# A change to a kernel

A Trainium2 kernel in Tile for eight cores. Each change is traced through the code before it is run; then its result is given, and at the end why.

## The inputs

From the reference program:

~~~python
D_MODEL = 1024
BATCH = 1
SEQ = 1024
DEPTH = 1
D_MIX = D_MODEL
RWKV_WIDTH = D_MIX // 2
RWKV_HEAD = 64
RWKV_HEADS = RWKV_WIDTH // RWKV_HEAD
GMLP_WIDTH = D_MIX - RWKV_WIDTH
GMLP_GROUPS = 8
GMLP_GROUP_DIM = GMLP_WIDTH // GMLP_GROUPS
CHUNK = 128
DECAY_LORA = 64
AAA_LORA = 64
GATE_LORA = 128
D_FF = 2816
RMS_EPS = 1e-6
GN_EPS = 64e-5
LN_EPS = 1e-5
FFN_RES_SCALE = 0.5
D_SHIFT = 3 * RWKV_WIDTH + DECAY_LORA + AAA_LORA + GATE_LORA
D_IN = D_SHIFT + 2 * GMLP_WIDTH
kernel_name = "hymba_rwkv7_gmlp_macaron"
_first_inputs = setup_float32
_narrow_inputs = setup_float32
~~~

The reference program's inputs, by name, type and shape, before any split over the cores:

~~~text
x: bfloat16 [1, 1024, 1024]
ffn1_norm: bfloat16 [1, 1024]
ffn1_w1: bfloat16 [1, 1024, 2816]
ffn1_w3: bfloat16 [1, 1024, 2816]
ffn1_w2: bfloat16 [1, 2816, 1024]
mix_norm: bfloat16 [1, 1024]
w_in: bfloat16 [1, 1024, 2816]
mu_shift: bfloat16 [1, 1792]
w0: bfloat16 [1, 512]
w_lora_up: bfloat16 [1, 64, 512]
a0: bfloat16 [1, 512]
a_lora_up: bfloat16 [1, 64, 512]
g_lora_up: bfloat16 [1, 128, 512]
k_k: bfloat16 [1, 512]
k_a: bfloat16 [1, 512]
r_k: bfloat16 [1, 8, 64]
gn_w: bfloat16 [1, 512]
gn_b: bfloat16 [1, 512]
sgu_ln_g: bfloat16 [1, 512]
sgu_ln_b: bfloat16 [1, 512]
sgu_w: bfloat16 [1, 8, 128, 128]
sgu_b: bfloat16 [1, 8, 128]
w_out: bfloat16 [1, 1024, 1024]
ffn2_norm: bfloat16 [1, 1024]
ffn2_w1: bfloat16 [1, 1024, 2816]
ffn2_w3: bfloat16 [1, 1024, 2816]
ffn2_w2: bfloat16 [1, 2816, 1024]
final_norm: bfloat16 [1024]
~~~

## The kernel

This version passes the check below. Parts that the changes do not touch are left out, as marked.

~~~python
from concourse import mybir
import concourse.bass as bass
import concourse.tile as tile
from concourse.replica_groups import get_cc_xor_peer_info
BF = mybir.dt.bfloat16
F32 = mybir.dt.float32
U16 = mybir.dt.uint16
ACT = mybir.ActivationFunctionType
ALU = mybir.AluOpType
AX = mybir.AxisListType.X
M8 = ("core_a", "core_b", "hbm")
GROUPS = [list(range(8))]
KAPPA = -0.6065306597126334
# ... lines 14 to 19 stand in the diff
        "ffn2_w1": (None, None, M8),
        "ffn2_w3": (None, None, M8),
        "ffn2_w2": (None, M8, None),
        "w0": (None, M8),
        "w_lora_up": (None, None, M8),
        "a0": (None, M8),
        "a_lora_up": (None, None, M8),
        "g_lora_up": (None, None, M8),
        "k_k": (None, M8),
        "k_a": (None, M8),
        "r_k": (None, M8, None),
        "gn_w": (None, M8),
        "gn_b": (None, M8),
    }
def bc(ap, n):
    return ap.unsqueeze(1).broadcast_to([ap.shape[0], n, ap.shape[1]])
def bl(ap, n):
    return ap.unsqueeze(2).broadcast_to([ap.shape[0], ap.shape[1], n])
def kernel(tc, ins, outs):
    nc = tc.nc
    V, S, G, T, D = nc.vector, nc.scalar, nc.gpsimd, nc.tensor, nc.sync
    pid = D.partition_id()
    from contextlib import ExitStack, contextmanager
    with ExitStack() as es:
        cp = es.enter_context(tc.sbuf_pool(name="const", bufs=1))
        wp = es.enter_context(tc.sbuf_pool(name="wts", bufs=1))
        ap = es.enter_context(tc.sbuf_pool(name="acts", bufs=1))
        pp = es.enter_context(tc.psum_pool(name="ps", bufs=8))
# ... lines 48 to 90 stand in the diff
        for a in range(0, 8, 2):
            D.dma_start(out=win[:, a:a + 2, :], in_=wsrc[:, a:a + 2, 0:1792])
        wba = wp.tile([128, 8, 672], BF, name="wba")
        hv = cp.tile([128, 10, 64], BF, name="hv")
        W0, A0, KK, KA, RK, GW, GB, MU = 0, 1, 2, 3, 4, 5, 6, 7
        for i, nm in enumerate(("w0", "a0", "k_k", "k_a", "r_k", "gn_w", "gn_b")):
            s = ins[nm][0] if nm == "r_k" else ins[nm]
            D.dma_start(out=hv[:, i, :], in_=s[0:1, :].broadcast_to([128, 64]))
        mus = ins["mu_shift"][0:1, 0:1536].rearrange("o (i h j) -> o i h j", i=3, h=8)
        for i in range(3):
            D.dma_start(out=hv[:, MU + i, :], in_=mus[:, i, bass.ds(pid, 1), :].rearrange("o h j -> o (h j)").broadcast_to([128, 64]))
        mul = cp.tile([128, 2], BF, name="mul")
        with nc.allow_non_contiguous_dma(reason="small"):
            D.dma_start(out=mul[:], in_=ins["mu_shift"][0, 1536:1792].rearrange("(k p) -> p k", p=128))
        wup = cp.tile([128, 128], BF, name="wup")
        G.memset(wup[:], 0.0)
        D.dma_start(out=wup[0:64, 0:64], in_=ins["w_lora_up"][0])
        D.dma_start(out=wup[64:128, 64:128], in_=ins["a_lora_up"][0])
        gup = cp.tile([128, 64], BF, name="gup")
        D.dma_start(out=gup[:], in_=ins["g_lora_up"][0])
        D.dma_start(out=wba[:], in_=wsrc[:, :, 1792:2464])
        wout = wp.tile([128, 8, 1024], BF, name="wout", tag="wout")
        n2g = cp.tile([128, 1024], BF, name="n2g")
        fng = cp.tile([128, 1024], BF, name="fng")
        def late_loads(after):
            for i in (D.dma_start(out=wout[:], in_=ins["w_out"][0].rearrange("(k p) f -> p k f", p=128)),
                      D.dma_start(out=n2g[:], in_=ins["ffn2_norm"][0:1, :].broadcast_to([128, 1024])),
                      D.dma_start(out=fng[:], in_=ins["final_norm"][:].unsqueeze(0).broadcast_to([128, 1024]))):
                tc.add_manual_dep(i.ins, after, SYNC, reason="after the exchanges")
        lng = cp.tile([128, 512], BF, name="lng")
        D.dma_start(out=lng[:], in_=ins["sgu_ln_g"][0:1, :].broadcast_to([128, 512]))
        lnb = cp.tile([128, 512], BF, name="lnb")
        D.dma_start(out=lnb[:], in_=ins["sgu_ln_b"][0:1, :].broadcast_to([128, 512]))
        wsg = ap.tile([128, 8, 128], BF, name="wsg")
        D.dma_start(out=wsg[:], in_=ins["sgu_w"][0].rearrange("g t s -> t g s"))
# ... lines 126 to 305 stand in the diff
        act_set(LNEXP)
        def reduce_recv(q, res):
            b = bank()
            cw = PIECES[q][1]
            rows = res + [recv[q][:, r, :] for r in range(8)]
            for i, rr_ in enumerate(rows):
                T.matmul(b[:, 0:cw], lhsT=idn[:], rhs=rr_, start=i == 0, stop=i == len(rows) - 1)
            return b
        def normed(src, pieces, gain, out, keep=None):
            ss = ap.tile([128, len(pieces)], F32, name="ss2", tag=f"ss2{len(pieces)}", bufs=2)
            xg = ap.tile([128, 1024], F32, name="xg", tag="xg")
            for q, (co, cw) in enumerate(pieces):
                jk = ap.tile([128, 1024], BF, name="junk", tag="junk", bufs=2)
                S.activation(jk[:, 0:cw], src[q], ACT.Square, scale=1.0 / 32, accum_out=ss[:, q:q + 1])
                V.tensor_tensor(xg[:, co:co + cw], src[q], gain[:, co:co + cw], ALU.mult)
            s1 = ap.tile([128, 1], F32, name="s1", tag="s1", bufs=2)
            V.tensor_reduce(s1[:], ss[:], AX, ALU.add)
            rs = rms_scale(s1[:], 1)
            if keep is not None:
                co, cw = pieces[-1]
                V.tensor_copy(keep[:, co:co + cw], src[-1])
            V.tensor_scalar(out[0], xg[:, 0:512], rs[:, 0:1], None, ALU.mult)
            S.activation(out[1], xg[:, 512:1024], ACT.Copy, scale=rs[:, 0:1])
# ... lines 329 to 338 stand in the diff
        def rms_late(get, pieces, gain, h, hT_, keep):
            n = len(pieces)
            ss = ap.tile([128, n], F32, name="ss2", tag=f"ss2{n}", bufs=2)
            prev = None
            last = n - 1
            bs = {}
            def gained(q):
                co, cw = pieces[q]
                V.tensor_tensor(h[:, co:co + cw], src[q], gain[:, co:co + cw], ALU.mult)
                jk = ap.tile([128, 1024], BF, name="junk", tag="junk", bufs=2)
                S.activation(jk[:, 0:cw], src[q], ACT.Square, scale=1.0 / 32, accum_out=ss[:, q:q + 1])
            def turned(q):
                co, cw = pieces[q]
                b = bank(BF)
                for k in range(co // 128, (co + cw) // 128):
                    T.transpose(b[:, k * 128 - co:(k + 1) * 128 - co], h[:, k * 128:(k + 1) * 128], idn[:])
                o, i = hT_[:, co // 128:(co + cw) // 128, :], b[:, 0:cw].rearrange("p (k t) -> p k t", t=128)
                V.tensor_copy(o, i) if q == last else S.copy(o, i)
            src = [None] * n
            for q in range(n):
                src[q] = get(q)
                gained(q)
                if q:
                    turned(q - 1)
            turned(last)
            s1 = ap.tile([128, 1], F32, name="s1", tag="s1", bufs=2)
            V.tensor_reduce(s1[:], ss[:], AX, ALU.add)
            rs = rms_scale(s1[:], 1)
            rp = ap.tile([128, 2], BF, name="rp", tag="rp", bufs=2)
            V.tensor_copy(rp[:, 0:1], rs[:])
            V.tensor_tensor(rp[:, 1:2], rs[:], rp[:, 0:1], ALU.subtract)
            def kept():
                for q, (co, cw) in enumerate(pieces):
                    V.tensor_copy(keep[:, co:co + cw], src[q])
            return rs, rp, kept
        with tc.manual_schedule(engines={ET.PE, ET.Activation, ET.DVE}):
            def x1b(q):
                co, cw = PIECES[q]
                return reduce_recv(q, [xo[:, co:co + cw]])[:, 0:cw]
            rs2, rp2, kept1 = rms_late(x1b, PIECES, mixg, h2, h2T, x1)
        def two_terms(x, name, after=None):
# ... lines 380 to 382 left out
            if after is not None:
                tc.add_manual_dep(i.ins, after, SYNC, reason="after the exchanges")
            G.tensor_tensor(lo_[:], x[:], hi[:], ALU.subtract)
            return hi, lo_
        onesr = cp.tile([128, 128], BF, name="onesr")
        G.memset(onesr[:], 1.0)
        def tri(name, conds, val=1.0):
            t = cp.tile([128, 128], BF, name=name)
            G.memset(t[:], val)
            for cs, ct, b0 in conds:
                sel(t[:], [[ct, 128]], cs, b0, ALU.is_ge, 0.0)
# ... lines 394 to 398 left out
        l_in = cp.tile([128, 128], BF, name="l_in")
        G.tensor_tensor(l_in[:], c_in[:], half[:], ALU.subtract)
        l_ex = cp.tile([128, 128], BF, name="l_ex")
        G.tensor_tensor(l_ex[:], c_ex[:], half[:], ALU.subtract)
        hones = cp.tile([128, 2], BF, name="hones")
        G.tensor_copy(hones[:, 0:1], half[:, 0:1])
        G.tensor_tensor(hones[:, 1:2], onesr[:, 0:1], half[:, 0:1], ALU.subtract)
        dsh = cp.tile([128, 128], BF, name="dsh")
        G.memset(dsh[:], 0.0)
        sel(dsh[:], [[-1, 128]], 1, 1, ALU.not_equal, 1.0)
        sel(dsh[:], [[-1, 128]], 1, 0, ALU.not_equal, -1.0)
        esh = cp.tile([128, 128], BF, name="esh")
        G.memset(esh[:], 0.0)
        sel(esh[:], [[1, 128]], 1, -127, ALU.not_equal, 1.0)
        sel(esh[:], [[0, 128]], 1, -127, ALU.is_ge, 0.0)
        mk2 = cp.tile([128, 2, 128], BF, name="mk2")
# ... lines 415 to 417 left out
        for b in (1, 2, 4, 8, 16, 32, 64):
            n = 64 // b
            m = cp.tile([128, n, b], BF, name=f"lev{b}")
            G.memset(m[:], 1.0)
            sel(m[:], [[-2 * b, n], [0, b]], 1, -b, ALU.is_ge, 0.0)
            sel(m[:], [[2 * b, n], [0, b]], -1, 2 * b - 1, ALU.is_ge, 0.0)
# ... lines 424 to 426 left out
            m = cp.tile([128, n, b], BF, name=f"levT{b}")
            G.memset(m[:], 1.0)
            sel(m[:], [[-2 * b, n], [0, b]], 1, 0, ALU.is_ge, 0.0)
            sel(m[:], [[2 * b, n], [0, b]], -1, b - 1, ALU.is_ge, 0.0)
# ... lines 431 to 434 left out
        aup = cp.tile([128, 2, 64], BF, name="aup")
        dmu = cp.tile([128, 2, 128], BF, name="dmu")
        dmi = cp.tile([128, 2, 128], BF, name="dmi")
        muf = cp.tile([128, 2], F32, name="muf")
        G.tensor_copy(muf[:], mul[:])
        muc = cp.tile([128, 2], F32, name="muc")
        G.tensor_scalar(muc[:], muf[:], -1.0, 1.0, ALU.mult, ALU.add)
        for j in range(2):
            G.tensor_scalar(dmu[:, j, :], idn[:], muf[:, j:j + 1], None, ALU.mult)
            G.tensor_scalar(dmi[:, j, :], idn[:], muc[:, j:j + 1], None, ALU.mult)
        for i, mm_ in enumerate((muc, muf)):
            G.tensor_scalar(aup[64:128, i, :], wup[64:128, 64:128], mm_[64:128, 0:1], None, ALU.mult)
        wsT = cp.tile([128, 8, 128], BF, name="wsT")
        def spatial():
            wsb = bank(BF)
            for g in range(8):
                T.transpose(wsb[:, g * 128:(g + 1) * 128], wsg[:, g, :], idn[:])
            S.copy(wsT[:].rearrange("p g t -> p (g t)"), wsb[:])
            G.tensor_tensor(wsT[:], wsT[:], bc(c_in[:], 8), ALU.mult)
        g8 = cp.tile([8, 8, 64], BF, name="g8")
        G.memset(g8[:], 1.0)
        sel(g8[:], [[-1, 8], [0, 64]], 1, 0, ALU.is_equal, 0.0)
        def to_T(src, nk, name):
            dst = ap.tile([128, nk, 128], BF, name=name)
            h = nk // 2
            for e in range(2):
                b = bank(BF)
                for k in range(h):
                    T.transpose(b[:, k * 128:(k + 1) * 128], src[:, (e * h + k) * 128:(e * h + k + 1) * 128], idn[:])
# ... lines 464 to 479 left out
        for z in (zall[0][:], zall[1][:, 0:4, :]):
            tc.add_manual_dep(G.memset(z.bitcast(F32), 0.0).ins, mark["cast"], SYNC, reason="after the sends")
# ... lines 482 to 502 left out
        R = [St(), St()]
        for g in range(2):
            R[g].g, R[g].c0 = g, 4 * g
        r0, r1 = R
        A = St()
        def ex_bcast(cc, q, out, in_, **kw):
            inc = cc.remote_dma_broadcast_einops(out, in_, remote_sem=cc.sems[q], **kw)
            cc.wait_inc(cc.sems[q], inc, acquire=[out])
# ... lines 511 to 532 left out
        def decay_lora(g):
# ... lines 534 to 536 left out
            R[g].thp = ap.tile([128, 512], BF, name="thp", tag=f"hT0_{g}")
# ... lines 538 to 559 left out
        A.x = {}
# ... lines 561 to 569 left out
        def t(shape, dt, name, bufs=2):
# ... lines 571 to 602 left out
        def k2_t1():
            A.t1 = ap.tile([128, 8, 64], F32, name="t1", tag="gv")
# ... lines 605 to 797 left out
        A.pm = ap.tile([128, 3, 8, 64], BF, name="pm")
        A.rkv = ap.tile([128, 3, 8, 64], BF, name="rkv")
        A.nkk = ap.tile([128, 8, 64], BF, name="nkk")
        A.sq = ap.tile([128, 8, 64], F32, name="sq")
        A.ss = ap.tile([128, 8], F32, name="kss")
        with tc.collective(replica_groups=GROUPS, shared_outs=[rlv[0], rlv[1], rr[:, 0], rr[:, 1], rr[:, 2]], sems=5) as cc, \
# ... lines 804 to 841 left out
            rw = es.enter_context(tc.sbuf_pool(name="rw", bufs=2, reuse_waits="tile"))
# ... lines 843 to 852 left out
            ex_bcast(cc, 4, rr[:, 2], prkv[:, 2], **a2a)
# ... lines 854 to 858 left out
            def pv(k0, k1):
                if k0 == 0:
                    bv["b"] = bank()
                for k in range(k0, k1):
# ... lines 863 to 867 left out
            pair_T(r1)
            pair_M(r0)
            pair_M(r1)
# ... lines 871 to 873 left out
            pair_M2(r1)
            pool_a()
            act_set(GELU)
            N2A = pair_N(r0, "MN2", 1, 0, c_ex) + pair_N(r1, "MN2", 1, 0, c_ex)
            N1R = pair_N(r0, "MN1", 0, 1, c_in) + pair_N(r1, "MN1", 0, 1, c_in)
            N2R = pair_N(r0, "MN2", 1, 1, c_in) + pair_N(r1, "MN2", 1, 1, c_in)
            def ln_sq():
                V.tensor_scalar(lst[:, 1:2], lst[:, 0:1], -1.0 / 512, None, ALU.mult)
                ljk = ap.tile([128, 512], BF, name="ljk", tag="s2", bufs=2)
                S.activation(ljk[:], gv[:], ACT.Square, bias=lst[:, 1:2], accum_out=lst[:, 2:3])
            level(0, [], [], [lambda: S.activation(gu[:], bu[:], ACT.Gelu, scale=rs2[:, 0:1])])
            shift_pm(2)
            late_loads(A.mark)
            x1h, x1l = two_terms(x1, "x1", A.mark)
            level(1, [N2A[0][0]], [N2A[0][1]], [lambda: S.activation(gv[:], bv["b"][:], ACT.Gelu, scale=rs2[:, 0:1], accum_out=lst[:, 0:1])])
# ... lines 889 to 897 left out
            u2_in(r1)
# ... lines 899 to 901 left out
            act_set(LNEXP)
            S.activation(lst[:, 3:4], lst[:, 2:3], ACT.Ln, scale=1.0 / 512, bias=epsc[:, 1:2])
            S.activation(lst[:, 3:4], lst[:, 3:4], ACT.Exp, scale=-0.5)
            level(5, [N1R[3][0], N2R[0][0]], [N1R[3][1], N2R[0][1]], [])
            wu(r0)
            wu(r1)
            V.tensor_scalar(gv[:], gv[:], lst[:, 1:2], lst[:, 3:4], ALU.add, ALU.mult)
            G.tensor_tensor(gv[:], gv[:], lng[:], ALU.mult)
            vn = ap.tile([128, 512], BF, name="vn")
            G.tensor_tensor(vn[:], gv[:], lnb[:], ALU.add)
# ... lines 912 to 917 left out
            states_in(r1)
            x2b = [bank(), bank()]
            fill = []
            for q, xx in enumerate((x1h, x1l)):
                for dh in range(2):
                    fill.append((x2b[dh][:], idn[:], xx[:, dh * 512:(dh + 1) * 512], q == 0))
            def filler(n):
                for _ in range(n):
                    o, l, r, st = fill.pop(0)
                    T.matmul(o, lhsT=l, rhs=r, start=st, stop=False)
            step(3)
            out_g(r1)
# ... lines 930 to 945 left out
            for g in range(8):
                T.matmul(b[:, g * 64:(g + 1) * 64], lhsT=wsT[:, g, :], rhs=vn[:, g * 64:(g + 1) * 64], start=False, stop=g == 7)
            gn_rest(r0, 0, 4, G)
            yg = ap.tile([128, 512], BF, name="yg")
            out_in(r1)
            out_mm(4)
            out_mm(5)
            out_mm(6)
            step(7)
            V.tensor_tensor(yg[:, 0:256], b[:, 0:256], gu[:, 0:256], ALU.mult)
            out_mm(7)
            gn_stats(r1, 0, 3)
            gn_stats(r1, 3, 4)
            V.tensor_tensor(yg[:, 256:512], b[:, 256:512], gu[:, 256:512], ALU.mult)
            for q in range(4):
                gn_sub(r1, q)
            ygT = ap.tile([128, 4, 128], BF, name="ygT")
            for e in range(2):
                bt_ = bank(BF)
                for k in range(2):
                    T.transpose(bt_[:, k * 128:(k + 1) * 128], yg[:, (e * 2 + k) * 128:(e * 2 + k + 1) * 128], idn[:])
                S.copy(ygT[:, e * 2:e * 2 + 2, :], bt_[:, 0:256].rearrange("p (k t) -> p k t", k=2))
                filler(2)
            gn_add(r1, 0, 4)
            for dh in range(2):
                for k in range(4):
                    fill.append((x2b[dh][:], ygT[:, k, :], wout[:, 4 + k, dh * 512:(dh + 1) * 512], False))
            filler(8)
        yr = ap.tile([128, 8, 64], BF, name="yr")
        with tc.collective(replica_groups=GROUPS, shared_outs=[yr[:]], sems=1) as cc:
# ... lines 976 to 988 stand in the diff
            ss = ap.tile([128, 2], F32, name="ss3")
            def out_half(dh, k0, k1):
                for k in range(k0, k1):
                    T.matmul(x2b[dh][:], lhsT=yrT[:, k, :], rhs=wout[:, k, dh * 512:(dh + 1) * 512], start=False, stop=k == 3)
            def gain3(i):
                V.tensor_tensor(h3[:, i * 256:(i + 1) * 256], x2b[i // 2][:, (i % 2) * 256:(i % 2 + 1) * 256], n2g[:, i * 256:(i + 1) * 256], ALU.mult)
            def turn3(i):
                b = bank(BF)
                for k in range(2):
                    T.transpose(b[:, k * 128:(k + 1) * 128], h3[:, (i * 2 + k) * 128:(i * 2 + k + 1) * 128], idn[:])
                S.copy(h3T[:, i * 2:i * 2 + 2, :], b[:, 0:256].rearrange("p (k t) -> p k t", k=2))
                ex_bcast(cc, i, ha[i], h3T[:, i * 2:(i + 1) * 2, :].rearrange("p k t -> p (k t)"), repeat="R p f -> S p R f")
            def sq3(dh):
                jk = ap.tile([128, 1024], BF, name="junk", tag="junk", bufs=2)
                S.activation(jk[:, 0:512], x2b[dh][:], ACT.Square, scale=1.0 / 32, accum_out=ss[:, dh:dh + 1])
            out_half(0, 0, 4)
            gain3(0)
            gain3(1)
            out_half(1, 0, 2)
            turn3(0)
            out_half(1, 2, 4)
            turn3(1)
            gain3(2)
            gain3(3)
            sq3(0)
            turn3(2)
            turn3(3)
            sq3(1)
            s1 = ap.tile([128, 1], F32, name="s1", tag="s1", bufs=2)
# ... lines 1018 to 1050 stand in the diff
            s1 = ap.tile([128, 1], F32, name="s1f")
            ss = ap.tile([128, 3], F32, name="ssf")
            with ffn_down_rs(f2[1], rs5, [obt[:], oss[:]], 4) as cc:
                if True:
                    act_set(LNEXP)
                    for q, (co, cw) in enumerate(PIECES):
                        b = reduce_recv(q, [])
                        jk = ap.tile([128, 1024], BF, name="junk", tag="junk", bufs=2)
                        V.tensor_tensor(x2[:, co:co + cw], b[:, 0:cw], x2[:, co:co + cw], ALU.add)
                        S.activation(jk[:, 0:cw], x2[:, co:co + cw], ACT.Square, scale=1.0 / 32, accum_out=ss[:, q:q + 1])
                        V.tensor_tensor(of[:, co:co + cw], x2[:, co:co + cw], fng[:, co:co + cw], ALU.mult)
                    V.tensor_reduce(s1[:], ss[:], AX, ALU.add)
                sends = [(obt[:, :, co:co + cw], of[:, co:co + cw]) for co, cw in PIECES]
                sends[2:2] = [(oss[:], s1[:])]
                for arm in tc.SwitchCoreId([ET.Pool], n=128):
                    me = arm.logical % 8
                    to = get_cc_xor_peer_info(arm.logical, me, node_id_4=arm.node_id_4)
                    for i, (o, x_) in enumerate(sends):
                        cc.remote_dma(o[:, me, :], x_, remote_sem=cc.sems[3 + i], pid=to.peer_pid, routing_id=to.peer_routing_id, dma_engine_mask=to.peer_dma_mask)
                    if me == 0:
                        for i, (o, x_) in enumerate(sends):
                            inc = sum(bin(get_cc_xor_peer_info(arm.logical + r, r, node_id_4=arm.node_id_4).peer_dma_mask).count("1") for r in range(8))
                            cc.wait_inc(cc.sems[3 + i], inc, acquire=[o])
                    else:
                        cc.wait_entry_barrier(synchronizes=[])
        rs8 = ap.tile([128, 8], F32, name="rs8")
        ov = outs[0][0].rearrange("(r p) d -> p r d", p=128)
        with tc.manual_schedule(engines={ET.PE, ET.Activation, ET.DVE}):
            S.activation(rs8[:], oss[:].rearrange("p r o -> p (r o)"), ACT.Ln, bias=epsc[:, 0:1])
            S.activation(rs8[:], rs8[:], ACT.Exp, scale=-0.5)
            for c0, c1, rows in ((0, 768, (0, 1, 2, 4, 6, 8)), (768, 1024, (0, 4, 8))):
                for r0_, r1_ in zip(rows, rows[1:]):
                    for r in range(r0_, r1_):
                        V.tensor_scalar(obt[:, r, c0:c1], obt[:, r, c0:c1], rs8[:, r:r + 1], None, ALU.mult)
                    D.dma_start(out=ov[:, r0_:r1_, c0:c1], in_=obt[:, r0_:r1_, c0:c1])
~~~

## The check

Each version is built for the chip and then run in the instruction-level simulator with its race detector on. The run must end, and the outputs must be finite and agree with the reference within bounds. A version can fail by a data race, a semaphore race, a deadlock, NaN or inf, wrong values, a read of memory that it has not written, or a refusal by the build. The simulator fills memory that was never written with NaN and refuses most reads of bytes that still belong to an earlier tile. Tile gives a tile its slot at its first write; tiles of one tag take their slots in the order in which the code first writes them, while other ready work may be reordered; a deadlock over slots is found when the kernel is built. The race detector takes semaphore waits and drains, with what follows from them, as order. Queue order serves between TensorE's matmuls and transposes, except in the row-tile case below; on another engine it does not order a compute instruction's write after an earlier compute instruction's read, whatever the distance. It also counts as data races, when nothing orders them, two engines on one PSUM bank and 32-partition quadrant, reads included; two matmuls from different row tiles of one tiling mode into one bank and quadrant; and two Pool instructions in which different Q7 cores both read or both write the same 16 partitions, the cores being counted from each operand's start partition. A wait on an engine's compute instruction covers its earlier compute instructions. Most reads of SBUF or PSUM bytes last written under another tensor's name are refused, padding included.

## Change 1, to the kernel above

~~~diff
--- before.py
+++ after.py
@@ -14,6 +14,7 @@
 FT = ((0, 128), (128, 128), (256, 96))
 def input_shard_spec():
     return {
+        "x": (None, M8, None),
         "ffn1_w1": (None, None, M8),
         "ffn1_w3": (None, None, M8),
         "ffn1_w2": (None, M8, None),
@@ -48,43 +49,207 @@
         def bank(dt=F32):
             return pp.tile([128, 512 if dt == F32 else 1024], dt, name="bank", tag="bank")
         SYNC = mybir.DependencyInfo(mybir.DependencyClass.Sync, mybir.DependencyReason.DATA)
-        xin = ins["x"][0]
         n1c = cp.tile([128, 8], BF, name="n1c")
+        xo = ap.tile([128, 1024], BF, name="xo")
+        D.dma_start(out=xo[:], in_=ins["x"][0])
         with nc.allow_non_contiguous_dma(reason="small"):
-            D.dma_start(out=n1c[:], in_=ins["ffn1_norm"][0].rearrange("(k p) -> p k", p=128))
-        xrt = [ap.tile([128, 4, 1024], BF, name=f"xr{i}", tag=f"part{i}") for i in range(2)]
-        xr = [xrt[i // 4][:, i % 4, :] for i in range(8)]
-        for i in range(4):
-            D.dma_start(out=xr[i], in_=xin[i * 128:(i + 1) * 128, :])
-        def load_ffn(n, after=None):
-            class Q:
-                def dma_start(self, **k):
-                    i = nc.sync.dma_start(**k)
-                    if after is not None:
-                        tc.add_manual_dep(i.ins, after, SYNC, reason="after the exchanges")
-            D = Q()
-            w13 = wp.tile([128, 8, 2, 352], BF, name=f"w13_{n}", tag="w13")
-            w1, w3 = w13[:, :, 0, :], w13[:, :, 1, :]
-            w2 = wp.tile([128, 3, 1024], BF, name=f"w2_{n}", tag="w2")
-            s1 = ins[f"ffn{n}_w1"][0].rearrange("(k p) f -> p k f", p=128)
-            s3 = ins[f"ffn{n}_w3"][0].rearrange("(k p) f -> p k f", p=128)
-            cut = (0, 1, 2, 4, 6, 8) if n == 1 else (0, 8)
-            for k0, k1 in zip(cut, cut[1:]):
-                D.dma_start(out=w1[:, k0:k1, :], in_=s1[:, k0:k1, :])
-                D.dma_start(out=w3[:, k0:k1, :], in_=s3[:, k0:k1, :])
-            if n == 1:
-                for i in range(4, 8):
-                    D.dma_start(out=xr[i], in_=xin[i * 128:(i + 1) * 128, :])
-            D.dma_start(out=w2[:, 0:2, :], in_=ins[f"ffn{n}_w2"][0][0:256, :].rearrange("(k p) f -> p k f", p=128))
-            D.dma_start(out=w2[0:96, 2, :], in_=ins[f"ffn{n}_w2"][0][256:352, :])
-            return w13, w2
-        f1 = load_ffn(1)
-        xo = ap.tile([128, 1024], BF, name="xo")
-        D.dma_start(out=xo[:], in_=xin[bass.ds(pid * 128, 128), :])
+            nc.scalar.dma_start(out=n1c[:], in_=ins["ffn1_norm"][0].rearrange("(k p) -> p k", p=128))
+        def ffn_tiles(n):
+            return wp.tile([128, 8, 2, 352], BF, name=f"w13_{n}", tag="w13"), wp.tile([128, 3, 1024], BF, name=f"w2_{n}", tag="w2")
+        def load_ffn(n, ws, cuts, after=None):
+            def ld(o, i):
+                i = nc.sync.dma_start(out=o, in_=i)
+                if after is not None:
+                    tc.add_manual_dep(i.ins, after, SYNC, reason="after the exchanges")
+            w13, w2 = ws
+            for c in cuts:
+                if c is None:
+                    ld(w2[:, 0:2, :], ins[f"ffn{n}_w2"][0][0:256, :].rearrange("(k p) f -> p k f", p=128))
+                    ld(w2[0:96, 2, :], ins[f"ffn{n}_w2"][0][256:352, :])
+                else:
+                    for i, w in enumerate(("w1", "w3")):
+                        ld(w13[:, c[0]:c[1], i, :], ins[f"ffn{n}_{w}"][0].rearrange("(k p) f -> p k f", p=128)[:, c[0]:c[1], :])
+        f1 = ffn_tiles(1)
+        load_ffn(1, f1, ((0, 1), (1, 2), (2, 4)))
+        def sel(t, pat, cm, base, op, fill, src=None):
+            G.affine_select(out=t, in_=src if src is not None else t, pattern=pat, compare_op=op, fill=fill, base=base, channel_multiplier=cm)
+        idn = cp.tile([128, 128], BF, name="idn")
+        G.memset(idn[:], 0.0)
+        sel(idn[:], [[-1, 128]], 1, 0, ALU.not_equal, 1.0)
+        epsc = cp.tile([128, 4], F32, name="epsc")
+        for i, e in enumerate((1e-6, 1e-5, 64e-5, 0.0)):
+            V.memset(epsc[:, i:i + 1], e)
+        zero = cp.tile([128, 512], BF, name="zero")
+        V.memset(zero[:], 0.0)
+        lnc = cp.tile([128, 1], F32, name="lnc")
+        V.memset(lnc[:], 6.931471805599453)
+        n1f = cp.tile([128, 8], F32, name="n1f")
+        V.tensor_copy(n1f[:], n1c[:])
+        acts = {"prev": [], "set": None}
+        NOSYNC = mybir.DependencyInfo(mybir.DependencyClass.NoSync, mybir.DependencyReason.DATA)
+        class Act:
+            def _note(self, i):
+                if acts["set"] is not None:
+                    tc.add_manual_dep(i.ins, acts["set"], NOSYNC, reason="order")
+                acts["prev"].append(i.ins.name)
+                return i
+            def activation(self, *a, **k):
+                return self._note(nc.scalar.activation(*a, **k))
+            def copy(self, *a, **k):
+                return self._note(nc.scalar.copy(*a, **k))
+            def mul(self, *a, **k):
+                return self._note(nc.scalar.mul(*a, **k))
+        S = Act()
+        def act_set(name):
+            p = nc.scalar.preload_act_table_set(name)
+            for q in acts["prev"]:
+                tc.add_manual_dep(p.ins, q, NOSYNC, reason="order")
+            if not acts["prev"] and acts["set"] is not None:
+                tc.add_manual_dep(p.ins, acts["set"], NOSYNC, reason="order")
+            acts["prev"], acts["set"] = [], p.ins.name
+        LNEXP, SILU, GELU = "natural_log_exp_and_others", "silu_and_others", "gelu_and_others"
+        hT = []
+        def up_full(fw, u, rhs, k, th, f, which=(0, 1)):
+            for i in which:
+                T.matmul(u[i][:], lhsT=fw[0][:, k, i, f * 128:(f + 1) * 128], rhs=rhs(k, th), start=k == 0, stop=k == 7)
+        def up_e(fw, rhs, th):
+            e = bank()
+            for k in range(8):
+                for i in range(2):
+                    T.matmul(e[i * 64:(i + 1) * 64, :], lhsT=fw[0][:, k, i, 256:320], rhs=rhs(k, th), start=k == 0, stop=k == 7)
+            return e
+        def up_rest(fw, rhs):
+            r = bank()
+            for k in range(8):
+                for th in range(2):
+                    for i in range(2):
+                        o = th * 64 + i * 32
+                        T.matmul(r[o:o + 32, :], lhsT=fw[0][:, k, i, 320:352], rhs=rhs(k, th), start=k == 0, stop=k == 7)
+            return r
+        def silu_gate(o, u1, u3, sc, i0, i1, fn):
+            a1 = ap.tile([128, 512], F32, name="a2", tag="junk", bufs=2)
+            m = ap.tile([128, 512], BF, name="s2", tag="s2", bufs=2)
+            V.tensor_tensor(a1[i0:i0 + fn, :], u1, sc[i0:i0 + fn, :], ALU.mult)
+            S.activation(m[i1:i1 + fn, :], a1[i0:i0 + fn, :], ACT.Silu)
+            V.tensor_tensor(o, u3, m[i1:i1 + fn, :], ALU.mult)
+        def ffn_up(fw, rhs, sc, mid):
+            def full(f, th, u):
+                silu_gate(hT[f][th][:], u[0][:], u[1][:], sc(th), 0, 0, 128)
+            def part_e(th, e):
+                silu_gate(hT[2][th][0:64, :], e[0:64, :], e[64:128, :], sc(th), 0, 64, 64)
+            def part_r(th, r):
+                o = 64 * th
+                silu_gate(hT[2][th][64:96, :], r[o:o + 32, :], r[o + 32:o + 64, :], sc(th), o, o + 32, 32)
+            b = bank()
+            us = [(bank(), bank()) for _ in range(3)]
+            for k in range(8):
+                mid(k, b)
+                for f, th, u in ((0, 0, us[0]), (1, 0, us[1]), (0, 1, us[2])):
+                    up_full(fw, u, rhs, k, th, f)
+            e0 = up_e(fw, rhs, 0)
+            full(0, 0, us[0])
+            e1 = up_e(fw, rhs, 1)
+            full(1, 0, us[1])
+            r = up_rest(fw, rhs)
+            part_e(0, e0)
+            v = (bank(), bank())
+            for i in range(2):
+                for k in range(8):
+                    up_full(fw, v, rhs, k, 1, 1, (i,))
+                if i == 0:
+                    part_r(0, r)
+                    full(0, 1, us[2])
+            part_r(1, r)
+            part_e(1, e1)
+            full(1, 1, v)
+        def ffn_gathered(n):
+            hat = [ap.tile([128, 2, 8, 256], BF, name=f"ha{n}{i}", tag=f"actT{i}") for i in range(2)]
+            return [hat[i // 2][:, i % 2] for i in range(4)], ap.tile([128, 8, 2], BF, name=f"rsa{n}", tag="rsa")
+        def ffn_scaled_up(n, fw, ha, rsa):
+            hT[:] = [[ap.tile([128, 512], BF, name=f"hT{f}_{h}", tag=f"hT{f}_{h}") for h in range(2)] for f in range(3)]
+            sc = ap.tile([128, 2, 512], F32, name=f"rsb{n}", tag="xg")
+            rs5 = ap.tile([128, 8], F32, name=f"rs5{n}", tag="rs5")
+            def mid(k, b):
+                if k in (5, 6):
+                    th = k - 5
+                    for r in range(4):
+                        for i in range(2):
+                            T.matmul(b[:, r * 128:(r + 1) * 128], lhsT=rsa[:, th * 4 + r, i:i + 1].broadcast_to([128, 128]), rhs=idn[:], start=r == 0 and i == 0, stop=r == 3 and i == 1)
+                    mark["rsb"] = V.tensor_copy(sc[:, th, :], b[:]).ins.name
+                if k == 7:
+                    V.tensor_tensor(rs5[:], rsa[:, :, 0], rsa[:, :, 1], ALU.add)
+                    V.tensor_scalar(rs5[:], rs5[:], 0.5, None, ALU.mult)
+            ffn_up(fw, lambda k, th: ha[k // 2][:, th * 4:(th + 1) * 4, (k % 2) * 128:(k % 2 + 1) * 128], lambda th: sc[:, th, :], mid)
+            return rs5
+        PIECES = ((0, 512), (512, 256), (768, 256))
+        recv = []
+        mark = {}
+        @contextmanager
+        def ffn_down_rs(w2, scale, more=(), nmore=0):
+            def views(nm):
+                t0 = ap.tile([128, 8, 512], BF, name=f"{nm}0", tag={"rc": "actT0", "pt": "part0"}[nm])
+                t1 = ap.tile([128, 2, 8, 256], BF, name=f"{nm}1", tag={"rc": "actT1", "pt": "part1"}[nm])
+                return [t0[:], t1[:, 0], t1[:, 1]]
+            recv[:] = views("rc")
+            part = views("pt")
+            with tc.collective(replica_groups=GROUPS, shared_outs=recv + list(more), sems=3 + nmore) as cc:
+                if True:
+                    for q, (co, cw) in enumerate(PIECES):
+                        for tt in range(8):
+                            ps = bank()
+                            for f, (fo, fn) in enumerate(FT):
+                                T.matmul(ps[:, 0:cw], lhsT=hT[f][tt // 4][0:fn, (tt % 4) * 128:(tt % 4 + 1) * 128],
+                                         rhs=w2[0:fn, f, co:co + cw], start=f == 0, stop=f == 2)
+                            sc = scale[:, tt:tt + 1]
+                            if tt % 2 == 0:
+                                S.activation(part[q][:, tt, :], ps[:, 0:cw], ACT.Copy, scale=sc)
+                            else:
+                                mark["cast"] = V.tensor_scalar(part[q][:, tt, :], ps[:, 0:cw], sc, None, ALU.mult).ins.name
+                        inc = cc.remote_dma_broadcast_einops(recv[q], part[q], remote_sem=cc.sems[q], rearrange="R p S f -> S p R f")
+                        cc.wait_inc(cc.sems[q], inc, acquire=[recv[q]])
+                yield cc
+        def rms_scale(ss, n):
+            rs = ap.tile([128, n], F32, name="rs", tag=f"rs{n}", bufs=2)
+            S.activation(rs[:], ss, ACT.Ln, bias=epsc[:, 0:1])
+            S.activation(rs[:], rs[:], ACT.Exp, scale=-0.5)
+            return rs
+        def warm(n):
+            b = bank()
+            for i in range(n):
+                T.matmul(b[:], lhsT=zero[:, 0:128], rhs=zero[:], start=i == 0, stop=i == n - 1)
+        def ex_bcast(cc, q, out, in_, **kw):
+            inc = cc.remote_dma_broadcast_einops(out, in_, remote_sem=cc.sems[q], **kw)
+            cc.wait_inc(cc.sems[q], inc, acquire=[out])
+        def two_scale(rp, rs):
+            i = V.tensor_copy(rp[:, 0:1], rs)
+            V.tensor_tensor(rp[:, 1:2], rs, rp[:, 0:1], ALU.subtract)
+            return i.ins.name
+        ET = mybir.EngineType
+        ha1, rsa1 = ffn_gathered(1)
+        h1T = ap.tile([128, 8, 128], BF, name="h1T", tag="h3T")
+        rp1 = ap.tile([128, 2], BF, name="rp1", tag="rp3")
+        with tc.collective(replica_groups=GROUPS, shared_outs=ha1 + [rsa1[:]], sems=5) as cc, \
+                tc.manual_schedule(engines={ET.PE, ET.Activation, ET.DVE}):
+            act_set(LNEXP)
+            warm(6)
+            for i in range(4):
+                b = bank(BF)
+                for k in range(2):
+                    T.transpose(b[:, k * 128:(k + 1) * 128], xo[:, (i * 2 + k) * 128:(i * 2 + k + 1) * 128], idn[:])
+                mark[f"h{i}"] = V.tensor_tensor(h1T[:, i * 2:i * 2 + 2, :], b[:, 0:256].rearrange("p (k t) -> p k t", k=2), bl(n1f[:, i * 2:i * 2 + 2], 128), ALU.mult).ins.name
+                ex_bcast(cc, i, ha1[i], h1T[:, i * 2:(i + 1) * 2, :].rearrange("p k t -> p (k t)"), repeat="R p f -> S p R f")
+            s1 = ap.tile([128, 1], F32, name="s1", tag="s1", bufs=2)
+            jk = ap.tile([128, 1024], BF, name="junk", tag="junk", bufs=2)
+            S.activation(jk[:], xo[:], ACT.Square, scale=1.0 / 32, accum_out=s1[:])
+            two_scale(rp1, rms_scale(s1[:], 1)[:])
+            ex_bcast(cc, 4, rsa1[:], rp1[:], repeat="R p f -> S p R f")
+            act_set(SILU)
+            warm(9)
+        load_ffn(1, f1, ((4, 6),), mark["h0"])
+        load_ffn(1, f1, ((6, 8), None), mark["h3"])
         winp = tc.sbuf_pool(name="winp", bufs=1)
         wpl = winp.__enter__()
         win = wpl.tile([128, 8, 1792], BF, name="win")
-        rsb = [wpl.tile([128, 512], F32, name=f"rsb{h}") for h in range(2)]
         wsrc = ins["w_in"][0].rearrange("(k p) f -> p k f", p=128)
         mixg = cp.tile([128, 1024], BF, name="mixg")
         D.dma_start(out=mixg[:], in_=ins["mix_norm"][0:1, :].broadcast_to([128, 1024]))
@@ -126,180 +291,9 @@
         sgb8 = cp.tile([8, 128], BF, name="sgb8")
         D.dma_start(out=sgb8[:], in_=ins["sgu_b"][0])
         guph = cp.tile([128, 64], BF, name="guph")
-        def sel(t, pat, cm, base, op, fill, src=None):
-            G.affine_select(out=t, in_=src if src is not None else t, pattern=pat, compare_op=op, fill=fill, base=base, channel_multiplier=cm)
-        idn = cp.tile([128, 128], BF, name="idn")
-        G.memset(idn[:], 0.0)
-        sel(idn[:], [[-1, 128]], 1, 0, ALU.not_equal, 1.0)
-        epsc = cp.tile([128, 4], F32, name="epsc")
-        for i, e in enumerate((1e-6, 1e-5, 64e-5, 0.0)):
-            V.memset(epsc[:, i:i + 1], e)
-        zero = cp.tile([128, 512], BF, name="zero")
-        V.memset(zero[:], 0.0)
-        lnc = cp.tile([128, 1], F32, name="lnc")
-        V.memset(lnc[:], 6.931471805599453)
-        n1f = cp.tile([128, 8], F32, name="n1f")
-        V.tensor_copy(n1f[:], n1c[:])
-        acts = {"prev": [], "set": None}
-        NOSYNC = mybir.DependencyInfo(mybir.DependencyClass.NoSync, mybir.DependencyReason.DATA)
-        class Act:
-            def _note(self, i):
-                if acts["set"] is not None:
-                    tc.add_manual_dep(i.ins, acts["set"], NOSYNC, reason="order")
-                acts["prev"].append(i.ins.name)
-                return i
-            def activation(self, *a, **k):
-                return self._note(nc.scalar.activation(*a, **k))
-            def copy(self, *a, **k):
-                return self._note(nc.scalar.copy(*a, **k))
-            def mul(self, *a, **k):
-                return self._note(nc.scalar.mul(*a, **k))
-        S = Act()
-        def act_set(name):
-            p = nc.scalar.preload_act_table_set(name)
-            for q in acts["prev"]:
-                tc.add_manual_dep(p.ins, q, NOSYNC, reason="order")
-            if not acts["prev"] and acts["set"] is not None:
-                tc.add_manual_dep(p.ins, acts["set"], NOSYNC, reason="order")
-            acts["prev"], acts["set"] = [], p.ins.name
-        LNEXP, SILU, GELU = "natural_log_exp_and_others", "silu_and_others", "gelu_and_others"
-        hT = [[ap.tile([128, 512], BF, name=f"hT{f}_{h}", tag=f"hT{f}_{h}") for h in range(2)] for f in range(3)]
-        def up_full(fw, u, rhs, k, th, f):
-            for i in range(2):
-                T.matmul(u[i][:], lhsT=fw[0][:, k, i, f * 128:(f + 1) * 128], rhs=rhs(k, th), start=k == 0, stop=k == 7)
-        def up_e(fw, rhs, th):
-            e = bank()
-            for k in range(8):
-                for i in range(2):
-                    T.matmul(e[i * 64:(i + 1) * 64, :], lhsT=fw[0][:, k, i, 256:320], rhs=rhs(k, th), start=k == 0, stop=k == 7)
-            return e
-        def up_rest(fw, rhs):
-            r = bank()
-            for k in range(8):
-                for th in range(2):
-                    for i in range(2):
-                        o = th * 64 + i * 32
-                        T.matmul(r[o:o + 32, :], lhsT=fw[0][:, k, i, 320:352], rhs=rhs(k, th), start=k == 0, stop=k == 7)
-            return r
-        def silu_gate(o, u1, u3, sc, i0, i1, fn):
-            a1 = ap.tile([128, 512], F32, name="a2", tag="junk", bufs=2)
-            m = ap.tile([128, 512], BF, name="s2", tag="s2", bufs=2)
-            V.tensor_tensor(a1[i0:i0 + fn, :], u1, sc[i0:i0 + fn, :], ALU.mult)
-            S.activation(m[i1:i1 + fn, :], a1[i0:i0 + fn, :], ACT.Silu)
-            V.tensor_tensor(o, u3, m[i1:i1 + fn, :], ALU.mult)
-        def ffn_up(fw, rhs, sc, mid):
-            def full(f, th, u):
-                silu_gate(hT[f][th][:], u[0][:], u[1][:], sc(th), 0, 0, 128)
-            def part_e(th, e):
-                silu_gate(hT[2][th][0:64, :], e[0:64, :], e[64:128, :], sc(th), 0, 64, 64)
-            def part_r(th, r):
-                o = 64 * th
-                silu_gate(hT[2][th][64:96, :], r[o:o + 32, :], r[o + 32:o + 64, :], sc(th), o, o + 32, 32)
-            us = [(bank(), bank()) for _ in range(2)]
-            for k in range(8):
-                mid(k)
-                for f in range(2):
-                    up_full(fw, us[f], rhs, k, 0, f)
-            e0 = up_e(fw, rhs, 0)
-            mid(8)
-            full(0, 0, us[0])
-            e1 = up_e(fw, rhs, 1)
-            mid(9)
-            full(1, 0, us[1])
-            r = up_rest(fw, rhs)
-            part_e(0, e0)
-            vs = [(bank(), bank()) for _ in range(2)]
-            for k in range(8):
-                up_full(fw, vs[0], rhs, k, 1, 0)
-            part_r(0, r)
-            part_r(1, r)
-            for k in range(8):
-                up_full(fw, vs[1], rhs, k, 1, 1)
-            part_e(1, e1)
-            full(0, 1, vs[0])
-            full(1, 1, vs[1])
-        PIECES = ((0, 512), (512, 256), (768, 256))
-        recv = []
-        mark = {}
-        @contextmanager
-        def ffn_down_rs(w2, scale, more=(), nmore=0):
-            def views(nm):
-                t0 = ap.tile([128, 8, 512], BF, name=f"{nm}0", tag={"rc": "actT0", "pt": "part0"}[nm])
-                t1 = ap.tile([128, 2, 8, 256], BF, name=f"{nm}1", tag={"rc": "actT1", "pt": "part1"}[nm])
-                return [t0[:], t1[:, 0], t1[:, 1]]
-            recv[:] = views("rc")
-            part = views("pt")
-            with tc.collective(replica_groups=GROUPS, shared_outs=recv + list(more), sems=3 + nmore) as cc:
-                if True:
-                    for q, (co, cw) in enumerate(PIECES):
-                        for tt in range(8):
-                            ps = bank()
-                            for f, (fo, fn) in enumerate(FT):
-                                T.matmul(ps[:, 0:cw], lhsT=hT[f][tt // 4][0:fn, (tt % 4) * 128:(tt % 4 + 1) * 128],
-                                         rhs=w2[0:fn, f, co:co + cw], start=f == 0, stop=f == 2)
-                            sc = scale[:, tt:tt + 1]
-                            if tt % 2 == 0:
-                                S.activation(part[q][:, tt, :], ps[:, 0:cw], ACT.Copy, scale=sc)
-                            else:
-                                mark["cast"] = V.tensor_scalar(part[q][:, tt, :], ps[:, 0:cw], sc, None, ALU.mult).ins.name
-                        inc = cc.remote_dma_broadcast_einops(recv[q], part[q], remote_sem=cc.sems[q], rearrange="R p S f -> S p R f")
-                        cc.wait_inc(cc.sems[q], inc, acquire=[recv[q]])
-                yield cc
-        def rms_scale(ss, n):
-            rs = ap.tile([128, n], F32, name="rs", tag=f"rs{n}", bufs=2)
-            S.activation(rs[:], ss, ACT.Ln, bias=epsc[:, 0:1])
-            S.activation(rs[:], rs[:], ACT.Exp, scale=-0.5)
-            return rs
-        rs1 = ap.tile([128, 8], F32, name="rsd1")
-        xT = [ap.tile([128, 8, 512], BF, name=f"xT{h}", tag=f"actT{h}") for h in range(2)]
-        def stage1(h, kss):
-            for ks in kss:
-                bs = {k2: bank(BF) for k2 in ks}
-                for i in range(4):
-                    for k2 in ks:
-                        for kk in range(2):
-                            T.transpose(bs[k2][:, kk * 512 + i * 128: kk * 512 + (i + 1) * 128], xr[h * 4 + i][:, (k2 * 2 + kk) * 128:(k2 * 2 + kk + 1) * 128], idn[:])
-                for k2 in ks:
-                    for kk in range(2):
-                        V.tensor_scalar(xT[h][:, k2 * 2 + kk, :], bs[k2][:, kk * 512:(kk + 1) * 512], n1f[:, k2 * 2 + kk:k2 * 2 + kk + 1], None, ALU.mult)
-        def stage1_sq(h):
-            ss = ap.tile([128, 4], F32, name="ss", tag="ss", bufs=2)
-            for i in range(4):
-                jk = ap.tile([128, 1024], BF, name="junk", tag="junk", bufs=2)
-                S.activation(jk[:], xr[h * 4 + i], ACT.Square, scale=1.0 / 32, accum_out=ss[:, i:i + 1])
-            return rms_scale(ss[:], 4)
-        def stage1b(h, rs):
-            rp = ap.tile([128, 2, 4], BF, name="rp1", tag="rp1", bufs=2)
-            V.tensor_copy(rp[:, 0], rs[:])
-            V.tensor_tensor(rp[:, 1], rs[:], rp[:, 0], ALU.subtract)
-            V.tensor_scalar(rs1[:, h * 4:(h + 1) * 4], rs[:], 0.5, None, ALU.mult)
-            b = bank()
-            for t_ in range(4):
-                for i in range(2):
-                    T.matmul(b[:, t_ * 128:(t_ + 1) * 128], lhsT=rp[:, i, t_:t_ + 1].broadcast_to([128, 128]), rhs=idn[:], start=t_ == 0 and i == 0, stop=t_ == 3 and i == 1)
-            V.tensor_copy(rsb[h][:], b[:])
-        ET = mybir.EngineType
-        r1 = lambda k, th: xT[th][:, k, :]
         with tc.manual_schedule(engines={ET.PE, ET.Activation, ET.DVE}):
-            act_set(LNEXP)
-            wz = bank()
-            for i in range(7):
-                T.matmul(wz[:], lhsT=zero[:, 0:128], rhs=zero[:], start=i == 0, stop=i == 6)
-            stage1(0, ((0, 1, 2, 3),))
-            s0 = stage1_sq(0)
-            s1_ = stage1_sq(1)
-            act_set(SILU)
-            def mid(k):
-                if k == 5:
-                    stage1b(0, s0)
-                if k == 6:
-                    stage1(1, ((0, 1),))
-                if k == 8:
-                    stage1(1, ((2, 3),))
-                if k == 9:
-                    stage1b(1, s1_)
-            ffn_up(f1, r1, lambda th: rsb[th], mid)
-            with ffn_down_rs(f1[1], rs1):
+            rs5 = ffn_scaled_up(1, f1, ha1, rsa1)
+            with ffn_down_rs(f1[1], rs5):
                 pass
         wbb = wp.tile([128, 8, 2, 352], BF, name="wbb", tag="w13")[:, :, 0, :]
         D.dma_start(out=wbb, in_=wsrc[:, :, 2464:2816])
@@ -329,10 +323,6 @@
             if keep is not None:
                 for q, (co, cw) in enumerate(pieces[:-1]):
                     V.tensor_copy(keep[:, co:co + cw], src[q])
-        def warm(n):
-            b = bank()
-            for i in range(n):
-                T.matmul(b[:], lhsT=zero[:, 0:128], rhs=zero[:], start=i == 0, stop=i == n - 1)
         x1 = ap.tile([128, 1024], F32, name="x1", tag="x1")
         h2 = ap.tile([128, 1024], BF, name="h2", tag="h2")
         h2T = ap.tile([128, 8, 128], BF, name="h2T")
@@ -976,13 +966,11 @@
             inc = cc.remote_dma_broadcast_einops(yr[:], yall[:], remote_sem=cc.sems[0], rearrange="R p S f -> S p R f")
             cc.wait_inc(cc.sems[0], inc, acquire=[yr[:]])
         act_set(LNEXP)
-        hat = [ap.tile([128, 2, 8, 256], BF, name=f"ha{i}", tag=f"actT{i}") for i in range(2)]
-        ha = [hat[i // 2][:, i % 2] for i in range(4)]
-        rsa = ap.tile([128, 8, 2], BF, name="rsa")
+        ha, rsa = ffn_gathered(2)
         x2 = ap.tile([128, 1024], F32, name="x2", tag="x1")
         h3 = ap.tile([128, 1024], BF, name="h3", tag="h2")
-        h3T = ap.tile([128, 8, 128], BF, name="h3T")
-        rp3 = ap.tile([128, 2], BF, name="rp3")
+        h3T = ap.tile([128, 8, 128], BF, name="h3T", tag="h3T")
+        rp3 = ap.tile([128, 2], BF, name="rp3", tag="rp3")
         with tc.collective(replica_groups=GROUPS, shared_outs=ha + [rsa[:]], sems=5) as cc, \
                 tc.manual_schedule(engines={ET.PE, ET.Activation, ET.DVE}):
             yrT = to_T(yr[:].rearrange("p h j -> p (h j)"), 4, "yrT")
@@ -1018,33 +1006,17 @@
             V.tensor_copy(x2[:, 0:512], x2b[0][:])
             V.tensor_reduce(s1[:], ss[:], AX, ALU.add)
             rs3 = rms_scale(s1[:], 1)
-            mark["rp"] = V.tensor_copy(rp3[:, 0:1], rs3[:]).ins.name
-            V.tensor_tensor(rp3[:, 1:2], rs3[:], rp3[:, 0:1], ALU.subtract)
+            two_scale(rp3, rs3[:])
             ex_bcast(cc, 4, rsa[:], rp3[:], repeat="R p f -> S p R f")
             act_set(SILU)
             V.tensor_copy(x2[:, 512:1024], x2b[1][:])
             warm(10)
-        f2 = load_ffn(2, A.mark)
+        f2 = ffn_tiles(2)
+        load_ffn(2, f2, ((0, 8), None), A.mark)
         obt = wp.tile([128, 8, 1024], BF, name="oa", tag="wout")
         oss = ap.tile([128, 8, 1], F32, name="oss")
-        r2 = lambda k, th: ha[k // 2][:, th * 4:(th + 1) * 4, (k % 2) * 128:(k % 2 + 1) * 128]
-        hT = [[ap.tile([128, 512], BF, name=f"hT{f}_{h}", tag=f"hT{f}_{h}") for h in range(2)] for f in range(3)]
-        rsb2 = ap.tile([128, 2, 512], F32, name="rsb2", tag="xg")
-        def scales(th):
-            b = bank()
-            for r in range(4):
-                for i in range(2):
-                    T.matmul(b[:, r * 128:(r + 1) * 128], lhsT=rsa[:, th * 4 + r, i:i + 1].broadcast_to([128, 128]), rhs=idn[:], start=r == 0 and i == 0, stop=r == 3 and i == 1)
-            mark["rsb"] = V.tensor_copy(rsb2[:, th, :], b[:]).ins.name
-        rs5 = ap.tile([128, 8], F32, name="rs5")
-        def mid2(k):
-            if k == 5:
-                scales(0)
-                scales(1)
-                V.tensor_tensor(rs5[:], rsa[:, :, 0], rsa[:, :, 1], ALU.add)
-                V.tensor_scalar(rs5[:], rs5[:], 0.5, None, ALU.mult)
         with tc.manual_schedule(engines={ET.PE, ET.Activation, ET.DVE}):
-            ffn_up(f2, r2, lambda th: rsb2[:, th, :], mid2)
+            rs5 = ffn_scaled_up(2, f2, ha, rsa)
             for z in (obt[:].bitcast(F32), oss[:]):
                 tc.add_manual_dep(G.memset(z, 0.0).ins, mark["rsb"], SYNC, reason="after the exchange")
             of = ap.tile([128, 1024], BF, name="of")
~~~

### Trace

1. Hunks in the diff's order.
- Spec: `x` becomes sharded, `(None, M8, None)`.
- Preamble: the `xrt` tiles (tags `part0`, `part1`) go. `xo` is loaded whole, `n1c` comes over the scalar queue, and `load_ffn` is split into `ffn_tiles` and cut lists. Constants and helpers move up. `ffn_up` now takes banks `b` and three pairs. `ffn_gathered` and `ffn_scaled_up` are new, as is a collective with 5 semaphores on `ha1`, `rsa1`, with new tiles `h1T` (tag `h3T`) and `rp1` (tag `rp3`). `rsb` leaves `winp`.
- Old stage 1 goes. FFN1 becomes `ffn_scaled_up(1, ...)` and `ffn_down_rs(f1[1], rs5)`.
- `warm` moves up. The FFN2 gather uses `ffn_gathered(2)`, `two_scale`, and tags `h3T`, `rp3`, `rsa`. FFN2 uses the shared functions.

2. Does the sharded `x` give each core the rows it had? Old: `xin[bass.ds(pid * 128, 128), :]`. New: `ins["x"][0]`, which is 1024/8 = 128 rows by 1024, exactly `xo`. The other M8 inputs, such as `k_k`, are used beside `mus[:, i, bass.ds(pid, 1), :]`, so shard number and `pid` already correspond in the passing version. The output row order `me = arm.logical % 8` is unchanged. The rows match.

3. The transposes in the new collective. For i = 0, `b[:, 0:128]` and `b[:, 128:256]` take `xo` columns 0 to 255; for i = 3, columns 768 to 1023. `T.transpose` writes bf16 into `bank(BF)`, with 128 columns per run, even and aligned, so each element lands at its own address by the Trainium skill's PSUM page. Then `V.tensor_tensor(h1T[:, i * 2:i * 2 + 2, :], b[...], bl(n1f[...], 128), ALU.mult)` has shapes [128, 2, 128] throughout, one PSUM input, and SBUF output. Partition p of block c holds feature 128c + p, and `n1f[p, c]` is the gain of that feature. The operands are legal and the gain sits on the right axis.

4. Who writes `idn`, `n1f`, `zero`, `epsc` before they are read? `G.memset` and `sel` write `idn`, `V.tensor_copy(n1f[:], n1c[:])` follows the scalar-queue load, and the `V.memset` lines cover the others. All stand above the collective under the same names, and Tile derives the waits. `rms_scale`, `warm`, `mark` and `ET` are defined above their first call. The `hT[:] =` form mutates the list that `ffn_up` and `ffn_down_rs` close over, so both see six new tiles per FFN.

5. Gather layout. `ha1[0]` is `hat[0][:, 0]`, [128, 8, 256]; `ha1[3]` is `hat[1][:, 1]`. The send is [128, 256] per core with `repeat="R p f -> S p R f"`, so slot R gets core R's 128 tokens. The reader takes `ha[k // 2][:, th * 4:(th + 1) * 4, (k % 2) * 128:(k % 2 + 1) * 128]`: k = 0 reads `ha[0]` columns 0 to 127, k = 5 reads `ha[2]` columns 128 to 255, k = 7 reads `ha[3]` columns 128 to 255. At th = 1 it takes cores 4 to 7, N = 512. Semaphores 0 to 3 serve the four pieces and 4 serves `rsa1`; each has one broadcast and one `wait_inc` with `acquire`, and `sems=5` matches. No increment can meet another's wait.

6. Scales. `s1` is the mean square (1/32 squared is 1/1024); `two_scale` gives high and low bf16 parts. In `mid`, k = 5 gives th = 0 and k = 6 gives th = 1. Eight matmuls fill `b`: only r = 0, i = 0 starts, clearing the bank's bits; i = 1 adds; r = 1 to 3 find clear bits on new columns and overwrite, as the Trainium skill's PSUM page describes. At k = 6 the same `b` is started again; could it overwrite data still being copied? `V.tensor_copy(sc[:, th, :], b[:])` reads the same tile, so Tile makes the PE wait for DVE, and DVE has nothing before that copy that needs later PE work. At k = 7, `rs5` is (hi + lo)·0.5, matching the old `rs1`. The first `sc` reader, `full(0, 0, ...)`, comes after k = 7.

7. Can eight banks deadlock? `b` is created first but first written at k = 5. First writes: six in `us` at k = 0, `b`, then `e0`: eight live. `e1` needs a ninth; `b` has been fully read after k = 6, so its slot frees. `r` takes a slot freed by `full(0, 0)`, issued on DVE before. `v` needs two: the other bank of `us[0]`, and one of `us[1]` after `full(1, 0)`, which only needs banks already filled. `part_r(0, r)` and `full(0, 1, us[2])` need finished groups. In `ffn_down_rs` banks turn over after each cast. Both FFNs now run this order, and no cycle appears.

8. Row tiles and bank sharing. `up_e` and `up_rest` use K = 128 with different column tiles, one quadrant set per group, so `start` in one does not clear another. `up_full(..., (i,))` fills `v[0]` then `v[1]` whole. DVE reads a bank only when the tile's writers are done. This leaves no collision.

9. Shared tags. `ha10`, `ha11` sit in `actT0`, `actT1`, then `rc0`, `rc1` take those slots. Could a fast peer write `recv` while this core still reads `ha1`? `recv` is in `shared_outs` of the next `tc.collective`, the mechanism that also covers `ha` then `rc` in FFN2; its slot needs `ha1`'s matmuls finished. `h1T` and `rp1` give way to `h3T` and `rp3`, all fully rewritten before reading. `xg` now serves `rsb1` too, same 4096 bytes, and both `th` halves are written before reading. `hT[2]` is read only on 0 to 95, all written.

10. Loads and dependencies. Cuts (0,1), (1,2), (2,4), (4,6), (6,8) plus `None` cover k = 0 to 7 and w2, with rows 0 to 95 of its last block. The waits on `mark["h0"]` and `mark["h3"]` point at earlier DVE multiplies, which need only `xo`, loaded first on the same queue. This gives delay, not a cycle. FFN2 loads with (0, 8), as before.

11. ScalarE sets: LNEXP for Ln and Exp, then SILU before FFN1, and `act_set(LNEXP)` remains before the reductions. `mark["rp"]` is dropped; no printed line reads it, nor `rs1`, `xT`, `r2`, and left-out lines cannot be checked.

12. Space: `winp` loses 4096 bytes, and `rs1`, `ss`, `rp1` of stage 1 go. The new tiles share existing tags, so no growth appears.

13. Weighing: no fault followed from any step. The riskiest new access is the peers' write of `recv` over `ha1`'s slot, closed by `shared_outs=recv + list(more)` with the slot release. The forecast is that the version completes with right values; what remains uncertain is the first collective's behaviour and the unseen lines.

Verdict before the run: it passes the check (chance of passing: 80 in 100).

### Result

The version passed the check.

## Why change 1 passed

A near version deadlocked:

~~~text
concourse.bass_interp.DeadlockException: Deadlock detected!
Tile thp_826 (needed by I-827, InstActivation from kernel.py::97) is waiting for a slot of tag 'hT0_0' of pool 'acts' (bufs=1); all of that tag's slots are held by hT0_0_136.
If the tiles on a line above must be live at the same time, raise bufs= for their tag or give some of them another tag.
Core 0, ins I-832, InstActivation from kernel.py::97 deadlocked waiting for instruction I-827, InstActivation from kernel.py::97 to start in instruction I-832
Core 0, ins I-852, InstActivation from kernel.py::97 deadlocked waiting for instruction I-832, InstActivation from kernel.py::97 to start in instruction I-852
[cut]
~~~

From that version to this one:

~~~diff
--- before.py
+++ after.py
@@ -109,5 +109,5 @@
             acts["prev"], acts["set"] = [], p.ins.name
         LNEXP, SILU, GELU = "natural_log_exp_and_others", "silu_and_others", "gelu_and_others"
-        hT = [[ap.tile([128, 512], BF, name=f"hT{f}_{h}", tag=f"hT{f}_{h}") for h in range(2)] for f in range(3)]
+        hT = []
         def up_full(fw, u, rhs, k, th, f, which=(0, 1)):
             for i in which:
@@ -167,4 +167,5 @@
             return [hat[i // 2][:, i % 2] for i in range(4)], ap.tile([128, 8, 2], BF, name=f"rsa{n}", tag="rsa")
         def ffn_scaled_up(n, fw, ha, rsa):
+            hT[:] = [[ap.tile([128, 512], BF, name=f"hT{f}_{h}", tag=f"hT{f}_{h}") for h in range(2)] for f in range(3)]
             sc = ap.tile([128, 2, 512], F32, name=f"rsb{n}", tag="xg")
             rs5 = ap.tile([128, 8], F32, name=f"rs5{n}", tag="rs5")
~~~

The easiest place to break was the reuse of the `hT` tiles. `ffn_up` and `ffn_down_rs` run twice, as they did before the change, and between the two uses `decay_lora` takes two of the same slots: `R[g].thp = ap.tile([128, 512], BF, name="thp", tag=f"hT0_{g}")`, in pool `acts` with one slot for tag `hT0_0`. The line that keeps it right is `hT[:] = [[ap.tile(...` inside `ffn_scaled_up`: each FFN gets its own six tiles, so the first set's last reader is a matmul of the first `ffn_down_rs`, and the slot is free before `thp` is first written. The second set is first written in FFN2, after `thp` is done.

The near version made the tiles once, beside `LNEXP, SILU, GELU`. Those tiles are then also written and read in FFN2, so they stay live across the middle of the kernel. The message says just that: `thp_826` waits for a slot of tag `hT0_0` (bufs=1), held by `hT0_0_136`. The holder's later uses stand behind the activation that needs `thp`, likely on the manually ordered queues. The rule is Tile's, and the message agrees with it: a slot is released only after all accessors of its tile. The old code made a second `hT` before FFN2, which protected it.

On a chip. No chip run of this version is shown, and a pass in the simulator leaves that open.

The trace in hindsight. The forecast was right. Step 4 came closest: it saw that `hT[:] =` gives "six new tiles per FFN", but used this only for name binding; step 9 listed shared tags and left out `thp` on `hT0_{g}`, the tag that decides the case. Step 7's account of the banks holds: `e1` takes the slot of `b`, `r` and `v` those of `us[0]` and one of `us[1]`, and `full(1, 0)` needs only banks already filled. Step 10 is false in "which need only `xo`": the multiplies also read `n1f`, which comes from `n1c` over the scalar queue, and their transposes read `idn`; neither depends on the delayed loads, so its conclusion of delay without a cycle stands. Step 3 says the transposed groups are two of 128 columns, which holds. Step 11's doubt about unseen readers of `rs1` or `mark["rp"]` is settled, as is the first collective's behaviour in the simulator. Step 11 rested partly on left-out lines.

To carry over. When inline code becomes a helper called twice, check that tiles whose tag another tile uses between the calls are created anew per call; one tile object kept for both calls holds its only slot throughout.
